# A change to a kernel

A Trainium2 kernel in Tile. Each change is traced through the code before it is run; then its result is given, and at the end why.

## The inputs

From the reference program:

~~~python
D_MODEL = 1024
BATCH = 1
SEQ = 512
DEPTH = 2
DEC_BATCH = 8
DEC_SEQ = 1
PAST_LEN = 1024
PAGE_SIZE = 128
N_A_LAYERS = DEPTH // 2
N_B_LAYERS = DEPTH - N_A_LAYERS
HG_HEADS = 8
HG_DK = D_MODEL // HG_HEADS
HG_DV = D_MODEL // HG_HEADS
HG_CHUNK = 64
N_Q_HEADS = 16
N_KV_HEADS = 4
GROUP = N_Q_HEADS // N_KV_HEADS
HEAD_DIM = D_MODEL // N_Q_HEADS
WINDOW = 128
D_FF = 4 * D_MODEL
ROPE_THETA = 10000.0
EPS = 1e-6
ATTN_SCALE = 1.0 / math.sqrt(HEAD_DIM)
kernel_name = "yoco_hgrn2_swa_sink_decoder_step"
F32 = jnp.float32
_drawn_inputs = setup_inputs
def setup_inputs(seed: int = 0) -> dict:
    key = jax.random.key(seed)
    ks = jax.random.split(key, 32)
    n = lambda k, shape, s: jax.random.normal(k, shape, dtype=F32) * s
    D = D_MODEL
    return {
        "x_prompt": n(ks[0], (BATCH, SEQ, D), 1.0),
        "x_sample": n(ks[1], (DEC_BATCH, DEC_SEQ, D), 1.0),
        "c_prompt": n(ks[2], (BATCH, D), 1.0),
        "c_sample": n(ks[3], (DEC_BATCH, D), 1.0),
        "state_hgrn": n(ks[4], (N_A_LAYERS, DEC_BATCH, HG_HEADS, HG_DK, HG_DV), 0.3),
        "cache_k": n(ks[5], (DEC_BATCH, WINDOW, N_KV_HEADS, HEAD_DIM), 1.0),
        "cache_v": n(ks[6], (DEC_BATCH, WINDOW, N_KV_HEADS, HEAD_DIM), 1.0),
        "w_ada": n(ks[7], (DEPTH, D, 6 * D), 0.5 * D ** -0.5),
        "b_ada": n(ks[8], (DEPTH, 6 * D), 0.02),
        "norm1_g": 1.0 + n(ks[9], (DEPTH, D), 0.02),
        "norm2_g": 1.0 + n(ks[10], (DEPTH, D), 0.02),
        "hg_w_in": n(ks[11], (N_A_LAYERS, D, 4 * D), D ** -0.5),
        "hg_w_out": n(ks[12], (N_A_LAYERS, D, D), D ** -0.5),
        "hg_lower_bounds": n(ks[13], (N_A_LAYERS, D), 0.1),
        "hg_gn_g": 1.0 + n(ks[14], (N_A_LAYERS, HG_DV), 0.02),
        "kv_w_ada": n(ks[15], (D, 2 * D), 0.5 * D ** -0.5),
        "kv_b_ada": n(ks[16], (2 * D,), 0.02),
        "kv_norm_g": 1.0 + n(ks[17], (D,), 0.02),
        "w_kv": n(ks[18], (D, 2 * N_KV_HEADS * HEAD_DIM), D ** -0.5),
        "k_norm_g": 1.0 + n(ks[19], (HEAD_DIM,), 0.02),
        "w_q": n(ks[20], (N_B_LAYERS, D, N_Q_HEADS * HEAD_DIM), D ** -0.5),
        "q_norm_g": 1.0 + n(ks[21], (N_B_LAYERS, HEAD_DIM), 0.02),
        "sinks": n(ks[22], (N_B_LAYERS, N_Q_HEADS), 0.5),
        "w_o": n(ks[23], (N_B_LAYERS, N_Q_HEADS * HEAD_DIM, D), (N_Q_HEADS * HEAD_DIM) ** -0.5),
        "w_up": n(ks[24], (DEPTH, D, D_FF), D ** -0.5),
        "w_down": n(ks[25], (DEPTH, D_FF, D), D_FF ** -0.5),
    }
def setup_inputs(seed=0):
    import zlib
    import numpy as np
    out = dict(_drawn_inputs(seed))
    spreads = {}
    factors = {'norm1_g': 2.794,
     'norm2_g': 4.55,
     'hg_gn_g': 8.0,
     'kv_norm_g': 8.929,
     'k_norm_g': 7.855,
     'q_norm_g': 64.0,
     'sinks': 64.0,
     'kv_b_ada': 2.837}
    for name, (base, spread) in spreads.items():
        noise = np.random.default_rng([zlib.crc32(name.encode()), seed]).standard_normal(out[name].shape)
        drawn = base * np.exp(spread * noise) if base else spread * noise
        out[name] = __import__('jax').numpy.asarray(drawn.astype(out[name].dtype))
    for name, factor in factors.items():
        out[name] = (out[name] * factor).astype(out[name].dtype)
    return out
~~~

## The kernel

This version passes the check below.

~~~python
from contextlib import ExitStack
import concourse.bass as bass
import concourse.tile as tile
from concourse import mybir
from concourse.masks import make_identity
from concourse._compat import with_exitstack
F32 = mybir.dt.float32
F32R = mybir.dt.float32r
U32 = mybir.dt.uint32
AF = mybir.ActivationFunctionType
ALU = mybir.AluOpType
AX = mybir.AxisListType
P = 128
D = 1024
KT = D // P
L = 512
NS = 8
T = L + NS
HEADS = 8
NB = L // P
FF = 4096
NQ, NKV, HD = 16, 4, 64
GROUP = NQ // NKV
EPS = 1e-6
SCALE = 0.125
LEVELS = (1, 2, 4, 8, 16)
WB = 4
PRIO = 400
HALVES = ((0, 256), (256, 520))
SH1, SC1, G1, SH2, SC2, G2 = range(6)
KVSH, KVSC = 12, 13
def _ap(base, offset, dims):
    return bass.AP(base.tensor, base.offset + offset, [list(base.ap[0])] + [list(d) for d in dims])
@with_exitstack
def yoco_kernel(ctx: ExitStack, tc: tile.TileContext, I, O, dbg=None):
    nc = tc.nc
    pe, dve, act, pool, sp = nc.tensor, nc.vector, nc.scalar, nc.gpsimd, nc.sync
    def open_pool(stack, name, bufs=1, psum=False):
        if psum:
            return stack.enter_context(tc.tile_pool(name=name, bufs=bufs, space=bass.MemoryType.PSUM))
        return stack.enter_context(tc.tile_pool(name=name, bufs=bufs))
    cst = open_pool(ctx, "cst")
    wp = open_pool(ctx, "wp", 2)
    actp = open_pool(ctx, "actp")
    tmp = open_pool(ctx, "tmp", 4)
    adas = {}
    mmp = open_pool(ctx, "mmp", 4, psum=True)
    psp = open_pool(ctx, "psp", 4, psum=True)
    def ps():
        return psp.tile([P, 512], F32, name="ps")
    def mmt():
        return mmp.tile([P, 512], F32, name="mm")
    def dump(name, ap):
        if dbg is not None and name in dbg:
            sp.dma_start(out=dbg[name], in_=ap)
    ident = cst.tile([P, P], F32, name="ident")
    make_identity(nc, ident)
    ones = cst.tile([P, P], F32, name="ones")
    pool.memset(ones, 1.0)
    X = cst.tile([P, KT, T], F32, name="X")
    MOD = cst.tile([P, 14, KT, 9], F32, name="MOD")
    cT = cst.tile([P, KT, 32], F32, name="cT")
    BT = cst.tile([P, 112], F32, name="BT")
    GT = cst.tile([P, 49], F32, name="GT")
    lbt = cst.tile([P, 2, KT], F32, name="lbt")
    acc = cst.tile([P, 5 * P], F32, name="acc")
    pool.memset(acc[:, T:], 0.0)
    pool.memset(cT, 0.0)
    expo = cst.tile([P, 8], F32, name="expo")
    pool.memset(expo, -0.5)
    N1 = [GT[:, 8 * l:8 * l + 8] for l in range(2)]
    N2 = [GT[:, 16 + 8 * l:24 + 8 * l] for l in range(2)]
    KVN = GT[:, 32:40]
    GN = GT[:, 48:49]
    def bc(ap, axis, n):
        a = ap.unsqueeze(axis)
        s = list(a.shape)
        s[axis] = n
        return a.broadcast_to(s)
    def ada(vec, half):
        if vec < 12:
            src = I["w_ada"][vec // 6, :, (vec % 6) * D + half * 512:(vec % 6) * D + half * 512 + 512]
        else:
            src = I["kv_w_ada"][:, (vec - 12) * D + half * 512:(vec - 12) * D + half * 512 + 512]
        src = src.rearrange("(r k p) f -> r p k f", p=P, k=4)
        acc_ps = ps()
        for r in range(2):
            wt = adas["p"].tile([P, 4, 512], F32, name="adaw")
            sp.dma_start(out=wt, in_=src[r])
            for kk in range(4):
                pe.matmul(acc_ps[32 * kk:32 * kk + 32, :], cT[:, 4 * r + kk, :], wt[:, kk, :],
                          start=(r == 0), stop=(r == 1))
        sb = tmp.tile([P, 512], F32, name="adasb", bufs=1)
        act.copy(sb, acc_ps)
        tp = ps()
        for t in range(4):
            pe.transpose(out=tp[:, t * P:(t + 1) * P], in_=sb[:, t * P:(t + 1) * P], identity=ident)
        red = tmp.tile([P, 4, 9], F32, name="adared", bufs=1)
        dve.tensor_reduce(red, tp.rearrange("p (t g j) -> p t j g", t=4, g=4)[:, :, 0:9, :], axis=AX.X, op=ALU.add)
        ks = slice(half * 4, half * 4 + 4)
        b = BT[:, vec * 8 + half * 4:vec * 8 + half * 4 + 4]
        dst = MOD[:, vec, ks, :]
        dve.tensor_tensor(dst, red, bc(b, 2, 9), ALU.add)
        g = {SC1: N1[0], SC2: N2[0], 6 + SC1: N1[1], 6 + SC2: N2[1], KVSC: KVN}.get(vec)
        if g is not None:
            dve.scalar_tensor_tensor(dst, dst, 1.0, bc(g[:, ks], 2, 9), ALU.add, ALU.mult)
    def square_acc(j, h):
        a, b = HALVES[h]
        if j == 0:
            act.activation(acc[:, a:b], X[:, 0, a:b], AF.Square)
        else:
            sq = tmp.tile([P, 264], F32, name="sq", tag="t")
            act.activation(sq[:, 0:b - a], X[:, j, a:b], AF.Square)
            dve.tensor_tensor(acc[:, a:b], acc[:, a:b], sq[:, 0:b - a], ALU.add)
    def rstd_bcast(h):
        a, b = HALVES[h]
        t0, nt = ((0, 2), (2, 3))[h]
        pm = ps()
        for t in range(nt):
            pe.matmul(pm[:, t:t + 1], acc[:, (t0 + t) * P:(t0 + t + 1) * P], ones[:, 0:1], start=True, stop=True)
        rs = tmp.tile([P, 2, 3], F32, name="rs", bufs=2)
        dve.tensor_scalar(rs[:, 0, 0:nt], pm[:, 0:nt], 1.0 / D, EPS, ALU.mult, ALU.add)
        pool.tensor_tensor(rs[:, 1, 0:nt], rs[:, 0, 0:nt], expo[:, 0:nt], ALU.pow)
        dg = tmp.tile([P, 3, P], F32, name="dg", bufs=1)
        dve.tensor_tensor(dg[:, 0:nt], bc(ident, 1, nt), bc(rs[:, 1, 0:nt], 2, P), ALU.mult)
        rb = ps()
        pe.matmul(rb[:, 0:b - a], ones, dg.rearrange("p a b -> p (a b)")[:, 0:b - a], start=True, stop=True)
        return rb[:, 0:b - a]
    def split_into(dst_hi, dst_lo, src, lo_eng=None):
        act.copy(dst_hi, src)
        (lo_eng or dve).tensor_tensor(dst_lo, src, dst_hi.bitcast(F32), ALU.subtract)
    def modulate(A, rb, h, va, vb):
        a = HALVES[h][0]
        for j in range(KT):
            t = tmp.tile([P, 264], F32, name="h0", tag="t")[:, 0:256]
            dve.scalar_tensor_tensor(t, X[:, j, a:a + 256], MOD[:, va, j, 8:9], rb[:, 0:256], ALU.mult, ALU.mult)
            hi = A[:, 0, j, a:a + 256]
            act.activation(hi, t, AF.Identity, bias=MOD[:, vb, j, 8:9])
            dve.scalar_tensor_tensor(A[:, 1, j, a:a + 256], t, MOD[:, vb, j, 8:9], hi.bitcast(F32),
                                     ALU.add, ALU.subtract)
            if h and j == 0:
                hs = tmp.tile([P, KT, NS], F32, name="hs", bufs=1)
                dve.tensor_tensor(hs, X[:, :, L:T], MOD[:, va, :, 0:NS], ALU.mult)
                dve.tensor_tensor(hs, hs, bc(rb[:, 256:264], 1, KT), ALU.mult)
                dve.tensor_tensor(hs, hs, MOD[:, vb, :, 0:NS], ALU.add)
                split_into(A[:, 0, :, L:T], A[:, 1, :, L:T], hs)
    def new_A():
        return actp.tile([P, 2, KT, T], F32R, name="A")
    def load_w(src):
        nk, cols = src.shape[0] // P, src.shape[1]
        raw = wp.tile([P, 2048], F32, name="wraw")[:, 0:nk * cols].rearrange("p (k f) -> p k f", k=nk)
        sp.dma_start(out=raw, in_=src.rearrange("(k p) f -> p k f", p=P))
        return raw
    def split_w(raw, lo_eng=None):
        nk, cols = raw.shape[1], raw.shape[2]
        w = wp.tile([P, 2, 1024], F32R, name="wsp", bufs=WB)[:, :, 0:nk * cols]
        w = w.rearrange("p s (k f) -> p s k f", k=nk)
        split_into(w[:, 0], w[:, 1], raw, lo_eng)
        return w
    def mm_half(w, A, h, k0=0):
        a, b = HALVES[h]
        nk = w.shape[2]
        m = mmt()
        for k in range(nk):
            for wi, ai in ((0, 0), (0, 1), (1, 0)):
                pe.matmul(m[:, 0:b - a], w[:, wi, k, :], A[:, ai, k0 + k, a:b],
                          start=(k == 0 and wi == 0 and ai == 0), stop=(k == nk - 1 and wi == 1))
        return m[:, 0:b - a]
    def residual(m, j, h, vg):
        a = HALVES[h][0]
        xv = X[:, j, a:a + 256]
        dve.scalar_tensor_tensor(xv, m[:, 0:256], MOD[:, vg, j, 8:9], xv, ALU.mult, ALU.add)
        if h:
            t = tmp.tile([P, NS], F32, name="xst")
            dve.tensor_tensor(t, m[:, 256:264], MOD[:, vg, j, 0:NS], ALU.mult)
            dve.tensor_tensor(X[:, j, L:T], X[:, j, L:T], t, ALU.add)
    def project(wsrc, A, vg, k0=0, nk=KT, by_half=False, lo_eng=None, after=None):
        for hs in (((0,), (1,)) if by_half else ((0, 1),)):
            for s in range(4):
                raw = load_w(wsrc[k0 * P:(k0 + nk) * P, s * 256:(s + 1) * 256])
                for f in range(2):
                    w = split_w(raw[:, :, f * P:(f + 1) * P], lo_eng)
                    for h in hs:
                        residual(mm_half(w, A, h, k0), 2 * s + f, h, vg)
                        if after:
                            after(2 * s + f, h)
    def mlp(l, A, up, fill, after):
        U = {}
        def up_chunk(c):
            u = up.tile([P, 2, KT, T], F32R, name="u")
            for s in range(4):
                raw = load_w(I["w_up"][l, :, c * D + s * 256:c * D + (s + 1) * 256])
                for f in range(2):
                    w = split_w(raw[:, :, f * P:(f + 1) * P])
                    j = 2 * s + f
                    for h in range(2):
                        a, b = HALVES[h]
                        m = mm_half(w, A, h)
                        r = tmp.tile([P, 264], F32, name="rl", tag="t")[:, 0:b - a]
                        act.activation(r, m, AF.Relu)
                        dve.tensor_tensor(r, r, r, ALU.mult)
                        split_into(u[:, 0, j, a:b], u[:, 1, j, a:b], r)
                if fill:
                    ada(*fill.pop(0))
            U[c] = u
        def down_chunk(c):
            project(I["w_down"][l, c * D:(c + 1) * D, :], U.pop(c), 6 * l + G2, by_half=(c == 3 and l == 0),
                    after=after if c == 3 else None)
        up_chunk(0)
        for c in range(1, 4):
            up_chunk(c)
            down_chunk(c - 1)
        down_chunk(3)
    stA = ctx.enter_context(ExitStack())
    adas["p"] = open_pool(stA, "adaA", 1)
    with ExitStack() as st:
        sup = open_pool(st, "sup")
        keep = adas["p"]
        adas["p"] = open_pool(st, "adaS", 5)
        C = sup.tile([72, P], F32, name="C")
        sp.dma_start(out=C[0:64, :], in_=I["c_sample"].rearrange("j (k p) -> (j k) p", p=P))
        sp.dma_start(out=C[64:72, :], in_=I["c_prompt"].rearrange("j (k p) -> (j k) p", p=P))
        sig = sup.tile([72, P], F32, name="sig")
        act.activation(sig, C, AF.Sigmoid)
        dve.tensor_tensor(sig, sig, C, ALU.mult)
        p0 = ps()
        pe.transpose(out=p0[:, 0:72], in_=sig, identity=ident[0:72, 0:72])
        dve.tensor_copy(cT[:, :, 0:9], p0[:, 0:72].rearrange("p (j k) -> p k j", k=KT))
        BR = sup.tile([112, P], F32, name="BR")
        sp.dma_start(out=BR[0:96, :], in_=I["b_ada"].rearrange("l (r p) -> (l r) p", p=P))
        sp.dma_start(out=BR[96:112, :], in_=I["kv_b_ada"].rearrange("(r p) -> r p", p=P))
        GR = sup.tile([49, P], F32, name="GR")
        for r0, n in ((0, "norm1_g"), (16, "norm2_g"), (40, "hg_lower_bounds"), (48, "hg_gn_g")):
            src = I[n].rearrange("l (r p) -> (l r) p", p=P)
            sp.dma_start(out=GR[r0:r0 + src.shape[0], :], in_=src)
        sp.dma_start(out=GR[32:40, :], in_=I["kv_norm_g"].rearrange("(r p) -> r p", p=P))
        p1 = ps()
        pe.transpose(out=p1[:, 0:112], in_=BR, identity=ident[0:112, 0:112])
        pe.transpose(out=p1[:, 112:161], in_=GR, identity=ident[0:49, 0:49])
        dve.tensor_copy(BT, p1[:, 0:112])
        dve.tensor_copy(GT, p1[:, 112:161])
        for v in (SH1, SC1):
            ada(v, 0)
        xs = sup.tile([NS, D], F32, name="xs")
        sp.dma_start(out=xs, in_=I["x_sample"].rearrange("b t d -> (b t) d"))
        xt = sup.tile([P, NB, D], F32, name="xt")
        for n in range(NB):
            sp.dma_start(out=xt[:, n, :], in_=I["x_prompt"][0, n * P:(n + 1) * P, :])
        p2 = ps()
        for j in range(KT):
            pe.transpose(out=p2[:, j * NS:(j + 1) * NS], in_=xs[:, j * P:(j + 1) * P], identity=ident[0:NS, 0:NS])
        dve.tensor_copy(X[:, :, L:T], p2[:, 0:64].rearrange("p (j s) -> p j s", s=NS))
        for j in range(KT):
            pj = ps()
            for n in range(NB):
                pe.transpose(out=pj[:, n * P:(n + 1) * P], in_=xt[:, n, j * P:(j + 1) * P], identity=ident)
            dve.tensor_copy(X[:, j, 0:L], pj)
            for h in range(2):
                square_acc(j, h)
        for v in (SH1, SC1):
            ada(v, 1)
        lraw = GT[:, 40:48]
        lm = sup.tile([P, 4, KT], F32, name="lm")
        dve.tensor_copy(lm[:, 0], lraw)
        dve.tensor_tensor(lm[:, 1], lraw, lm[:, 0], ALU.subtract)
        act.activation(lm[:, 1], lm[:, 1], AF.Exp)
        dve.reciprocal(lm[:, 2], lm[:, 1])
        dve.tensor_tensor(lm[:, 3], lm[:, 1], lm[:, 2], ALU.mult)
        dve.tensor_tensor(lbt[:, 0], lm[:, 3], lm[:, 3], ALU.subtract)
        dve.tensor_scalar(lbt[:, 1], lbt[:, 0], -1.0, 1.0, ALU.mult, ALU.add)
        adas["p"] = keep
    A = new_A()
    for h in range(2):
        modulate(A, rstd_bcast(h), h, SC1, SH1)
    dump("X0", X)
    with ExitStack() as st:
        hg = open_pool(st, "hg")
        hg2 = open_pool(st, "hg2", 2)
        o32 = hg.tile([P, HEADS, T], F32, name="o32")
        masks = hg.tile([P, len(LEVELS), P], F32, name="masks")
        sp.dma_start(out=masks, in_=I["hg_masks"].rearrange("l s t -> s l t"))
        masks_u = masks.bitcast(U32)
        dlt = hg.tile([P, 10], F32, name="dlt")
        sp.dma_start(out=dlt, in_=I["hg_delta"])
        smps = [hg.tile([P, 3, 4, 32], F32, name=f"smp{i}") for i in range(2)]
        for t in smps:
            pool.memset(t, 0.0)
        fss = [hg.tile([P, 2, NS], F32, name=f"fs{i}") for i in range(2)]
        win = I["hg_w_in"][0]
        def proj(grp, head, act_A):
            w = split_w(load_w(win[:, grp * D + head * P:grp * D + (head + 1) * P]), pool)
            for h in range(2):
                yield HALVES[h], mm_half(w, act_A, h)
        def proj_head(hd):
            KQ = hg2.tile([P, 2, T], F32, name="KQ")
            E = hg2.tile([P, 2, T], F32, name="E")
            V = hg2.tile([P, T], F32, name="V")
            pool.memset(E[:, 0, 0:L], 1.0)
            for (a, b), m in proj(1, hd, A):
                with tc.high_priority(offset=PRIO):
                    s = hg2.tile([P, 264], F32, name="sg")[:, 0:b - a]
                    act.activation(s, m, AF.Sigmoid)
                    dve.tensor_scalar(E[:, 1, a:b], s, lbt[:, 1, hd:hd + 1], lbt[:, 0, hd:hd + 1], ALU.mult, ALU.add)
                    dve.tensor_scalar(KQ[:, 0, a:b], E[:, 1, a:b], -1.0, 1.0, ALU.mult, ALU.add)
            for (a, b), m in proj(0, hd, A):
                with tc.high_priority(offset=PRIO):
                    s = hg2.tile([P, 264], F32, name="sg")[:, 0:b - a]
                    act.activation(s, m, AF.Sigmoid)
                    dve.tensor_tensor(KQ[:, 1, a:b], m, s, ALU.mult)
            for (a, b), m in proj(2, hd, A):
                with tc.high_priority(offset=PRIO):
                    act.copy(V[:, a:b], m)
            i, smp, fs = hd % 2, smps[hd // 2 % 2], fss[hd // 2 % 2]
            pool.tensor_copy(smp[:, 0:2, i, 0:NS], KQ[:, :, L:T])
            pool.tensor_copy(smp[:, 2, i, 0:NS], V[:, L:T])
            pool.tensor_copy(fs[:, i, :], E[:, 1, L:T])
            return KQ, E, V
        def gram(lhs, rhs):
            g = ps()
            for c in range(NB):
                pe.matmul(g[:, c * P:(c + 1) * P], lhs[:, c * P:(c + 1) * P], rhs[:, c * P:(c + 1) * P],
                          start=True, stop=True)
            return g.rearrange("p (c t) -> p c t", c=NB)
        def scan_head(h, KQ, E, V):
            att = hg2.tile([P, NB, P], F32, name="att")
            vT = ps()
            for c in range(NB):
                pe.transpose(out=vT[:, c * P:(c + 1) * P], in_=V[:, c * P:(c + 1) * P], identity=ident)
            vts = hg2.tile([P, L], F32, name="vts", bufs=1)
            act.copy(vts, vT)
            g = gram(KQ[:, 0, :], KQ[:, 1, :])
            dve.tensor_tensor(att, g, bc(ident, 1, NB), ALU.mult)
            big = {}
            for li, m in enumerate((1, 2, 4, 8, 16, 32, 64)):
                nb = L // (2 * m)
                dims = [[2 * m, nb], [T + m, 2], [1, m]]
                QK = hg2.tile([P, L], F32, name="QK", bufs=3)
                dve.tensor_tensor(_ap(QK, 0, [[2 * m, nb], [m, 2], [1, m]]), _ap(KQ, 0, dims), _ap(E, 0, dims), ALU.mult)
                tot = _ap(E, T + 2 * m - 1, [[2 * m, nb], [-m, 2], [0, m]])
                dve.tensor_tensor(_ap(E, 0, dims), _ap(E, 0, dims), tot, ALU.mult)
                if m <= 16:
                    g = gram(QK, QK)
                    dve.copy_predicated(att, bc(masks_u[:, li, :], 1, NB), g)
                else:
                    big[m] = QK
            g = ps()
            for c in range(NB):
                q = big[64][:, c * P:(c + 1) * P]
                pe.matmul(g[0:64, c * 64:(c + 1) * 64], q[:, 0:64], q[:, 64:128], start=True, stop=True)
            for c in range(NB):
                for b in range(2):
                    q = big[32][:, c * P + 64 * b:c * P + 64 * b + 64]
                    pe.matmul(g[64 * b:64 * b + 32, 256 + c * 32:256 + (c + 1) * 32], q[:, 0:32], q[:, 32:64],
                              start=True, stop=True)
            act.copy(att[0:64, :, 64:128], g[0:64, 0:256].rearrange("p (c t) -> p c t", c=NB))
            for b in range(2):
                act.copy(att[64 * b:64 * b + 32, :, 64 * b + 32:64 * b + 64],
                         g[64 * b:64 * b + 32, 256:384].rearrange("p (c t) -> p c t", c=NB))
            dve.tensor_tensor(KQ[:, :, 0:L], KQ[:, :, 0:L], E[:, :, 0:L], ALU.mult)
            kT = ps()
            for c in range(NB):
                pe.transpose(out=kT[:, c * P:(c + 1) * P], in_=KQ[:, 0, c * P:(c + 1) * P], identity=ident)
            kts = hg2.tile([P, L], F32, name="kts", bufs=1)
            act.copy(kts, kT)
            kv = ps()
            for c in range(NB):
                pe.matmul(kv[:, c * P:(c + 1) * P], kts[:, c * P:(c + 1) * P], vts[:, c * P:(c + 1) * P],
                          start=True, stop=True)
            S = hg2.tile([P, NB, P], F32, name="S", bufs=1)
            act.copy(S[:, 0], kv[:, 0:P])
            for c in range(1, NB):
                dve.scalar_tensor_tensor(S[:, c], S[:, c - 1], E[:, 1, c * P + P - 1:c * P + P], kv[:, c * P:(c + 1) * P],
                                         ALU.mult, ALU.add)
            sp.dma_start(out=O["hg_p"][0, 0, h], in_=S[:, NB - 1])
            po = ps()
            for c in range(NB):
                cs = slice(c * P, (c + 1) * P)
                pe.matmul(po[:, cs], att[:, c, :], vts[:, cs], start=True, stop=(c == 0))
                if c:
                    pe.matmul(po[:, cs], KQ[:, 1, cs], S[:, c - 1], start=False, stop=True)
            sq = hg2.tile([P, NB, P], F32, name="osq", bufs=1)
            act.activation(sq, po.rearrange("p (c v) -> p c v", c=NB), AF.Square)
            ms = hg2.tile([P, NB], F32, name="oms")
            dve.tensor_reduce(ms, sq, axis=AX.X, op=ALU.add)
            dve.tensor_scalar(ms, ms, 1.0 / P, EPS, ALU.mult, ALU.add)
            pool.tensor_tensor(ms, ms, expo[:, 0:NB], ALU.pow)
            dve.tensor_tensor(sq, po.rearrange("p (c v) -> p c v", c=NB), bc(ms, 2, P), ALU.mult)
            pt = ps()
            for c in range(NB):
                pe.transpose(out=pt[:, c * P:(c + 1) * P], in_=sq[:, c, :], identity=ident)
            act.activation(o32[:, h, 0:L], pt, AF.Copy, scale=GN)
        def sample_pair(p):
            smp, fs = smps[p % 2], fss[p % 2]
            S = hg.tile([P, 2, NS, P], F32, name="Ss")
            for i in range(2):
                sp.dma_start(out=S[:, i], in_=I["state_hgrn"][0, :, 2 * p + i].rearrange("b d v -> d b v"))
            tp = ps()
            pe.transpose(out=tp[:, 0:P], in_=smp[:, 0].rearrange("p a b -> p (a b)"), identity=ident)
            pe.transpose(out=tp[:, P:2 * P], in_=smp[:, 2].rearrange("p a b -> p (a b)"), identity=ident)
            kT = hg2.tile([P, 2, P], F32, name="skT", bufs=1)
            dve.tensor_tensor(kT, bc(tp[:, 0:P], 1, 2), bc(dlt[:, 8:10], 2, P), ALU.mult)
            vx = hg2.tile([P, NS, P], F32, name="vx", bufs=1)
            dve.tensor_tensor(vx, bc(tp[:, P:2 * P], 1, NS), bc(dlt[:, 0:8], 2, P), ALU.mult)
            for i in range(2):
                pool.tensor_tensor(S[:, i], S[:, i], bc(fs[:, i], 2, P), ALU.mult)
                for b in range(2):
                    kv = ps()
                    pe.matmul(kv, kT[:, i, :], vx[:, 4 * b:4 * b + 4, :], start=True, stop=True)
                    sv = S[:, i, 4 * b:4 * b + 4, :]
                    dve.tensor_tensor(sv, sv, kv.rearrange("p (b v) -> p b v", b=4), ALU.add)
                sp.dma_start(out=O["hg_s"][0, :, 2 * p + i].rearrange("b d v -> d b v"), in_=S[:, i])
            oo = hg2.tile([P, NS, P], F32, name="vx", bufs=1)[0:64]
            for b in range(2):
                po = ps()
                for i in range(2):
                    pe.matmul(po[32 * i:32 * i + 32, :], smp[:, 1, i, :], S[:, i, 4 * b:4 * b + 4, :], start=True, stop=True)
                dve.tensor_tensor(oo[:, 4 * b:4 * b + 4, :], po[0:64, :].rearrange("p (b v) -> p b v", b=4),
                                  bc(dlt[0:64, 4 * b:4 * b + 4], 2, P), ALU.mult)
            od = hg2.tile([64, P], F32, name="od", bufs=1)
            dve.tensor_reduce(od, oo.rearrange("p b v -> p v b"), axis=AX.X, op=ALU.add)
            sq = hg2.tile([64, P], F32, name="odq", bufs=1)
            ms = hg2.tile([64, 1], F32, name="odm")
            act.activation(sq, od, AF.Square, accum_out=ms)
            dve.tensor_scalar(ms, ms, 1.0 / P, EPS, ALU.mult, ALU.add)
            pool.tensor_tensor(ms, ms, expo[0:64, 0:1], ALU.pow)
            dve.tensor_scalar(od, od, ms, None, ALU.mult)
            pt = ps()
            pe.transpose(out=pt[:, 0:64], in_=od, identity=ident[0:64, 0:64])
            act.activation(o32[:, 2 * p:2 * p + 2, L:T], pt[:, 0:64].rearrange("p (i r) -> p i r", i=2)[:, :, 0:NS],
                           AF.Copy, scale=GN)
        fillA = [(v, h) for v in (G1, SH2, SC2) for h in range(2)]
        for hd in range(HEADS):
            c = proj_head(hd)
            scan_head(hd, *c)
            if hd % 2:
                sample_pair(hd // 2)
            if hd > 1:
                ada(*fillA.pop(0))
        dump("o32", o32)
        for hd in range(HEADS):
            for (a, b), m in proj(3, hd, A):
                s = hg2.tile([P, 264], F32, name="sg")[:, 0:b - a]
                act.activation(s, m, AF.Sigmoid)
                dve.tensor_tensor(s, m, s, ALU.mult)
                pool.tensor_tensor(o32[:, hd, a:b], o32[:, hd, a:b], s, ALU.mult)
        A = new_A()
        for j in range(HEADS):
            split_into(A[:, 0, j, :], A[:, 1, j, :], o32[:, j, :])
        project(I["hg_w_out"][0], A, G1, by_half=True, after=square_acc)
    stA.close()
    dump("X1", X)
    with ExitStack() as st:
        up = open_pool(st, "up0", 2)
        adas["p"] = open_pool(st, "adaB", 2)
        A = new_A()
        for h in range(2):
            modulate(A, rstd_bcast(h), h, SC2, SH2)
        fill = [(v, h) for v in (G2, KVSC, KVSH, 6 + SC1, 6 + SH1, 6 + G1, 6 + SC2, 6 + SH2) for h in range(2)]
        mlp(0, A, up, fill, square_acc)
        for h in range(2):
            ada(6 + G2, h)
    dump("X2", X)
    with ExitStack() as st:
        at = open_pool(st, "at")
        at2 = open_pool(st, "at2", 2)
        A = new_A()
        A2 = at.tile([P, 2, KT, T], F32R, name="A2")
        for h in range(2):
            rb = rstd_bcast(h)
            modulate(A, rb, h, KVSC, KVSH)
            modulate(A2, rb, h, 6 + SC1, 6 + SH1)
        rope = at.tile([P, 2, 2, 5, HD], F32, name="rope")
        sp.dma_start(out=rope[:, 0], in_=I["rope"].rearrange("c (n p) d -> p c n d", p=P))
        amask = at.tile([P, 3, P], F32, name="amask")
        sp.dma_start(out=amask, in_=I["att_masks"].rearrange("c s t -> s c t"))
        gkq = at.tile([P, 2, HD], F32, name="gkq")
        sp.dma_start(out=gkq[:, 0], in_=I["k_norm_g"].partition_broadcast(P))
        sp.dma_start(out=gkq[:, 1], in_=I["q_norm_g"][0].partition_broadcast(P))
        snk = at.tile([P, NQ], F32, name="snk")
        sp.dma_start(out=snk, in_=I["sinks"][0].partition_broadcast(P))
        H2 = HD // 2
        for c in (1, 0):
            g = gkq[:, c]
            pool.tensor_tensor(rope[:, c, 0], rope[:, 0, 0], bc(g, 1, 5), ALU.mult)
            for z in range(2):
                pool.tensor_tensor(rope[:, c, 1, :, z * H2:(z + 1) * H2], rope[:, 0, 1, :, z * H2:(z + 1) * H2],
                                   bc(g[:, (1 - z) * H2:(2 - z) * H2], 1, 5), ALU.mult)
        def head_rms(src, nr, tag):
            s3 = src.rearrange("p (h d) -> p h d", d=HD)
            sq = at2.tile([P, 256], F32, name="hsq", bufs=1)
            sqv = sq[0:nr].rearrange("p (h d) -> p h d", d=HD)
            act.activation(sqv, s3, AF.Square)
            ms = at2.tile([P, 4], F32, name=tag, bufs=4)
            m = ms[0:nr]
            dve.tensor_reduce(m, sqv, axis=AX.X, op=ALU.add)
            dve.tensor_scalar(m, m, 1.0 / HD, EPS, ALU.mult, ALU.add)
            pool.tensor_tensor(m, m, expo[0:nr, 0:4], ALU.pow)
            return m
        def rotate(src, nr, which, n, dst):
            s3 = src.rearrange("p (h d) -> p h d", d=HD)
            sw = at2.tile([P, 256], F32, name="hsw", bufs=1)[0:nr]
            dve.tensor_tensor(sw.rearrange("p (h c d) -> p h c d", c=2, d=H2),
                              _ap(src, H2, [[HD, 4], [-H2, 2], [1, H2]]),
                              bc(rope[0:nr, which, 1, n].rearrange("p (c d) -> p c d", c=2), 1, 4), ALU.mult)
            dve.tensor_tensor(dst, s3, bc(rope[0:nr, which, 0, n], 1, 4), ALU.mult)
            pool.tensor_tensor(dst, dst, sw.rearrange("p (h d) -> p h d", d=HD), ALU.add)
        def load_tok_w(src):
            raw = load_w(src)
            return [split_w(raw[:, 4 * q:4 * q + 4]) for q in range(2)]
        def tok_proj(A, w, n):
            nr = P if n < NB else NS
            cs = slice(n * P, n * P + nr)
            m = ps()
            for k in range(KT):
                for ai, wi in ((0, 0), (0, 1), (1, 0)):
                    pe.matmul(m[0:nr, 0:256], A[:, ai, k, cs], w[k // 4][:, wi, k % 4, :],
                              start=(k == 0 and ai == 0 and wi == 0), stop=(k == KT - 1 and ai == 1))
            return m[0:nr, 0:256]
        Kt = at.tile([P, 5, NKV, HD], F32, name="Kt")
        Vt = at.tile([P, 5, NKV, HD], F32, name="Vt")
        for half in range(2):
            w = load_tok_w(I["w_kv"][:, half * 256:(half + 1) * 256])
            for n in range(5):
                nr = P if n < NB else NS
                m = tok_proj(A, w, n)
                if half:
                    act.copy(Vt[0:nr, n], m.rearrange("p (h d) -> p h d", d=HD))
                else:
                    rs = head_rms(m, nr, "krs")
                    rotate(m, nr, 0, n, Kt[0:nr, n])
                    pool.tensor_tensor(Kt[0:nr, n], Kt[0:nr, n], bc(rs, 2, HD), ALU.mult)
        sp.dma_start(out=O["k_p"][0], in_=Kt[:, 3])
        sp.dma_start(out=O["v_p"][0], in_=Vt[:, 3])
        dump("Kt", Kt)
        dump("Vt", Vt)
        A = new_A()
        kzs = [at.tile([P, 2, 2, L], F32R, name=f"kz{i}") for i in range(2)]
        for kz in kzs:
            pool.memset(kz.bitcast(F32), 0.0)
        def keys(kvh):
            kz = kzs[kvh % 2]
            tp = ps()
            for n in range(NB):
                kd = at2.tile([P, 2, HD], F32, name="kd", bufs=1)
                pool.tensor_copy(kd, bc(Kt[:, n, kvh], 1, 2))
                pe.transpose(out=tp[:, n * P:(n + 1) * P], in_=kd.rearrange("p a d -> p (a d)"), identity=ident)
            for e in range(2):
                r = slice(64 * e, 64 * e + 64)
                split_into(kz[r, 0, e], kz[r, 1, e], tp[r, :])
        def queries(kvh, n, w):
            m = tok_proj(A2, w, n)
            rs = head_rms(m, P, "qrs")
            qt = at2.tile([P, GROUP, HD], F32, name="qt")
            rotate(m, P, 1, n, qt)
            return rs, qt
        def scores(kvh, n, rs, qt):
            kz = kzs[kvh % 2]
            tp = ps()
            for hp in range(2):
                pe.transpose(out=tp[:, hp * P:(hp + 1) * P], in_=qt[:, 2 * hp:2 * hp + 2].rearrange("p a d -> p (a d)"),
                             identity=ident)
            qT = at2.tile([P, 2, 256], F32R, name="qT")
            split_into(qT[:, 0], qT[:, 1], tp[:, 0:256])
            sc = at2.tile([P, GROUP, P], F32, name="sc")
            k0 = max(0, n - 1) * P
            wd = (n + 1) * P - k0
            for hp in range(2):
                gv = mmt()[:, 0:2 * wd].rearrange("p (e t) -> p e t", e=2)
                for i, (qi, ki) in enumerate(((0, 0), (0, 1), (1, 0))):
                    pe.matmul(gv, qT[:, qi, hp * P:(hp + 1) * P], kz[:, ki, :, k0:k0 + wd],
                              start=(i == 0), stop=(i == 2))
                sv = sc[:, 2 * hp:2 * hp + 2, :]
                if n:
                    act.copy(sv, gv[:, :, P:2 * P])
                    dve.copy_predicated(sv, bc(amask[:, 0].bitcast(U32), 1, 2), gv[:, :, 0:P])
                else:
                    dve.tensor_tensor(sv, gv, bc(amask[:, 2], 1, 2), ALU.add)
            hs = slice(GROUP * kvh, GROUP * (kvh + 1))
            mx = at2.tile([P, 5, GROUP], F32, name="mx", bufs=3)
            dve.tensor_scalar(mx[:, 4], rs, SCALE, None, ALU.mult)
            dve.reduce_max(mx[:, 0], sc, axis=AX.X)
            dve.tensor_tensor(mx[:, 0], mx[:, 0], mx[:, 4], ALU.mult)
            dve.tensor_tensor(mx[:, 0], mx[:, 0], snk[:, hs], ALU.max)
            dve.tensor_scalar(mx[:, 1], mx[:, 0], -1.0, None, ALU.mult)
            dve.tensor_tensor(mx[:, 2], snk[:, hs], mx[:, 0], ALU.subtract)
            act.activation(mx[:, 2], mx[:, 2], AF.Exp)
            for h in range(GROUP):
                act.activation(sc[:, h], sc[:, h], AF.Exp, scale=mx[:, 4, h:h + 1], bias=mx[:, 1, h:h + 1],
                               accum_out=mx[:, 3, h:h + 1])
            dve.tensor_tensor(mx[:, 3], mx[:, 3], mx[:, 2], ALU.add)
            dve.reciprocal(mx[:, 3], mx[:, 3])
            pool.tensor_tensor(sc, sc, bc(mx[:, 3], 2, P), ALU.mult)
            return sc
        def values(kvh, n, sc):
            pt = ps()
            for h in range(GROUP):
                pe.transpose(out=pt[:, h * P:(h + 1) * P], in_=sc[:, h], identity=ident)
            ptv = pt.rearrange("p (h t) -> p h t", h=GROUP)
            pc = at2.tile([P, 2, GROUP, P], F32, name="pc")
            dve.tensor_tensor(pc[:, 1], ptv, bc(amask[:, 1], 1, GROUP), ALU.mult)
            if n:
                dve.tensor_tensor(pc[:, 0], ptv, pc[:, 1], ALU.subtract)
            po = ps()
            for e in range(2):
                for b in ((0, 1) if n else (1,)):
                    pe.matmul(po[64 * e:64 * e + 64, 0:256], Vt[:, n - 1 + b, kvh, :], pc[:, b, e::2, :],
                              start=(b == 0 or n == 0), stop=(b == 1))
            pov = po[:, 0:256].rearrange("p (g t) -> p g t", g=2)
            ts = slice(n * P, (n + 1) * P)
            split_into(A[:, 0, 2 * kvh:2 * kvh + 2, ts], A[:, 1, 2 * kvh:2 * kvh + 2, ts], pov)
        qz = at.tile([P, NS, 32], F32, name="qz")
        pool.memset(qz, 0.0)
        snks = at.tile([P, 2], F32, name="snks")
        pool.memset(snks, 0.0)
        for b4 in range(4):
            sp.dma_start(out=snks[32 * b4:32 * b4 + 8, :], in_=I["sinks"][0].rearrange("(v r) -> r v", r=8))
        def sample_attention(kvp, qs):
            hs = slice(2 * kvp, 2 * kvp + 2)
            def window(cache, new, out):
                dst = at.tile([P, NS, P], F32, name="win")
                sp.dma_start(out=dst[0:P - 1].rearrange("p b (h d) -> p b h d", h=2),
                             in_=I[cache].rearrange("b j h d -> j b h d")[1:P, :, hs])
                sp.dma_start(out=dst[P - 1:P], in_=new[0:NS, 4, hs].rearrange("p h d -> p (h d)"))
                sp.dma_start(out=O[out].rearrange("b j h d -> j b h d")[:, :, hs],
                             in_=dst.rearrange("p b (h d) -> p b h d", h=2))
                return dst
            Ks = window("cache_k", Kt, "k_s")
            tp = ps()
            for g in range(GROUP):
                pe.transpose(out=tp[:, g * NS:(g + 1) * NS], in_=qs[:, g].rearrange("p c d -> p (c d)"),
                             identity=ident[0:NS, 0:NS])
            for c in range(2):
                r = slice(64 * c, 64 * c + 64)
                act.copy(qz[r, :, 4 * c:4 * c + 4], tp[r, 0:32].rearrange("p (g b) -> p b g", b=NS))
            sc = at2.tile([P, 4, P], F32, name="sc")[:, 0:2]
            g = ps()
            for bq in range(2):
                kT = ps()
                for b4 in range(4):
                    pe.transpose(out=kT[:, b4 * P:(b4 + 1) * P], in_=Ks[:, 4 * bq + b4, :], identity=ident)
                kTs = at2.tile([P, 4, P], F32, name="sc")
                act.copy(kTs, kT.rearrange("p (b t) -> p b t", b=4))
                for b4 in range(4):
                    pe.matmul(g[32 * b4:32 * b4 + 32, bq * P:(bq + 1) * P], qz[:, 4 * bq + b4, :], kTs[:, b4, :],
                              start=True, stop=True)
            act.copy(sc, g[:, 0:2 * P].rearrange("p (s t) -> p s t", s=2))
            mx = at2.tile([P, 4, 2], F32, name="smx")
            sk = snks[:, kvp:kvp + 1].broadcast_to([P, 2])
            dve.reduce_max(mx[:, 0], sc, axis=AX.X)
            dve.scalar_tensor_tensor(mx[:, 0], mx[:, 0], SCALE, sk, ALU.mult, ALU.max)
            dve.tensor_scalar(mx[:, 1], mx[:, 0], -1.0, None, ALU.mult)
            dve.tensor_tensor(mx[:, 2], sk, mx[:, 0], ALU.subtract)
            act.activation(mx[:, 2], mx[:, 2], AF.Exp)
            for h in range(2):
                act.activation(sc[:, h], sc[:, h], AF.Exp, scale=SCALE, bias=mx[:, 1, h:h + 1],
                               accum_out=mx[:, 3, h:h + 1])
            dve.tensor_tensor(mx[:, 3], mx[:, 3], mx[:, 2], ALU.add)
            dve.reciprocal(mx[:, 3], mx[:, 3])
            dve.tensor_tensor(sc, sc, bc(mx[:, 3], 2, P), ALU.mult)
            pt = ps()
            for h in range(2):
                pe.transpose(out=pt[:, h * P:(h + 1) * P], in_=sc[:, h], identity=ident)
            Vs = window("cache_v", Vt, "v_s")
            pts = at2.tile([P, 4, P], F32, name="sc")[:, 0:2]
            act.copy(pts, pt[:, 0:2 * P].rearrange("p (s t) -> p s t", s=2))
            po = ps()
            pov = po[:, 0:32].rearrange("p (f b) -> p f b", b=NS)
            for b in range(NS):
                for c in range(2):
                    col = 32 * (b % 4) + 4 * c
                    for e in range(2):
                        pe.matmul(pov[64 * e:64 * e + 64, 2 * c:2 * c + 2, b], Vs[:, b, c * HD:(c + 1) * HD],
                                  pts[:, b // 4, col + e:col + 4:2], start=True, stop=True)
            fs = slice(4 * kvp, 4 * kvp + 4)
            split_into(A[:, 0, fs, L:T], A[:, 1, fs, L:T], pov)
        def sample_queries(kvh, w, qs):
            m = tok_proj(A2, w, 4)
            rs = head_rms(m, NS, "qrs")
            t = at2.tile([P, GROUP, HD], F32, name="qt")[0:NS]
            rotate(m, NS, 1, 4, t)
            pool.tensor_tensor(qs[:, :, kvh % 2, :], t, bc(rs, 2, HD), ALU.mult)
        steps = [(kvh, n) for kvh in range(NKV) for n in range(NB)]
        q, p = {}, {}
        for i in range(len(steps) + 2):
            if i < len(steps):
                kvh, n = steps[i]
                if n == 0:
                    w = load_tok_w(I["w_q"][0, :, kvh * 256:(kvh + 1) * 256])
                    keys(kvh)
                    if kvh % 2 == 0:
                        qs = at.tile([NS, GROUP, 2, HD], F32, name="qs")
                q[i] = queries(kvh, n, w)
                if n == NB - 1:
                    sample_queries(kvh, w, qs)
            if 1 <= i <= len(steps):
                p[i - 1] = scores(*steps[i - 1], *q.pop(i - 1))
            if i >= 2:
                values(*steps[i - 2], p.pop(i - 2))
            if i < len(steps) and n == NB - 1 and kvh % 2:
                sample_attention(kvh // 2, qs)
        project(I["w_o"][0], A, 6 + G1, 0, 6)
        project(I["w_o"][0], A, 6 + G1, 6, 2, by_half=True, after=square_acc)
    dump("X3", X)
    with ExitStack() as st:
        up = open_pool(st, "up1", 2)
        yp = open_pool(st, "yp", 2)
        A = new_A()
        for h in range(2):
            modulate(A, rstd_bcast(h), h, 6 + SC2, 6 + SH2)
        ypr = O["y_p"][0].rearrange("(n p) d -> p n d", p=P)
        ysr = O["y_s"].rearrange("b t d -> (b t) d")
        def store(j, h):
            t = ps()
            y = yp.tile([P, 2, P], F32, name="y")
            for n in range(2):
                pe.transpose(out=t[:, n * P:(n + 1) * P], in_=X[:, j, (2 * h + n) * P:(2 * h + n + 1) * P], identity=ident)
            act.copy(y, t[:, 0:256].rearrange("p (n f) -> p n f", n=2))
            sp.dma_start(out=ypr[:, 2 * h:2 * h + 2, j * P:(j + 1) * P], in_=y)
            if h:
                pe.transpose(out=t[0:NS, 256:384], in_=X[:, j, L:T], identity=ident)
                ys = yp.tile([NS, P], F32, name="ys")
                act.copy(ys, t[0:NS, 256:384])
                sp.dma_start(out=ysr[:, j * P:(j + 1) * P], in_=ys)
        mlp(1, A, up, [], store)
_INS = ['x_prompt', 'x_sample', 'c_prompt', 'c_sample', 'state_hgrn', 'cache_k', 'cache_v',
        'w_ada', 'b_ada', 'norm1_g', 'norm2_g', 'hg_w_in', 'hg_w_out', 'hg_lower_bounds', 'hg_gn_g',
        'kv_w_ada', 'kv_b_ada', 'kv_norm_g', 'w_kv', 'k_norm_g', 'w_q', 'q_norm_g', 'sinks', 'w_o',
        'w_up', 'w_down']
_OUTS = [('y_p', (1, 512, 1024)), ('y_s', (8, 1, 1024)), ('hg_p', (1, 1, 8, 128, 128)),
         ('k_p', (1, 128, 4, 64)), ('v_p', (1, 128, 4, 64)), ('hg_s', (1, 8, 8, 128, 128)),
         ('k_s', (8, 128, 4, 64)), ('v_s', (8, 128, 4, 64))]
def _constants():
    import numpy as np
    f = np.float32
    i = np.arange(P)
    masks = np.stack([(i[:, None] // (2 * m) == i[None, :] // (2 * m)) & (i[:, None] % (2 * m) < m)
                      & (i[None, :] % (2 * m) >= m) for m in LEVELS]).astype(f)
    delta = np.zeros((P, 10), f)
    for r in range(P):
        if r % 32 < 8:
            delta[r, r % 32] = 1.0
            if r < 64:
                delta[r, 8 + r // 32] = 1.0
    half = HD // 2
    inv = f(10000.0) ** (-np.arange(half, dtype=f) / f(half))
    pos = np.concatenate([np.arange(L), np.full(P, 1024)]).astype(f)
    ang = pos[:, None] * inv[None, :]
    cos, sin = np.cos(ang), np.sin(ang)
    rope = np.stack([np.concatenate([cos, cos], 1), np.concatenate([-sin, sin], 1)]).astype(f)
    prev = (i[None, :] > i[:, None]).astype(f)
    cur = (i[:, None] <= i[None, :]).astype(f)
    neg = np.where(i[None, :] <= i[:, None], f(0), f(-1e30)).astype(f)
    return {"hg_masks": masks, "hg_delta": delta, "rope": rope, "att_masks": np.stack([prev, cur, neg])}
def kernel(**inputs):
    import numpy as _np
    import concourse.bacc as _bacc
    import concourse.tile as _tile
    from concourse import mybir as _mybir
    from concourse.bass_utils import run_bass_kernel_spmd as _run
    nc = _bacc.Bacc("TRN2", target_bir_lowering=False, num_devices=1)
    arrays, I, O = {}, {}, {}
    data = {n: _np.ascontiguousarray(inputs[n]) for n in _INS}
    data.update(_constants())
    for name, a in data.items():
        arrays[f"in_{name}_dram"] = a
        I[name] = nc.dram_tensor(f"in_{name}_dram", a.shape, _mybir.dt.from_np(a.dtype), kind="ExternalInput").ap()
    for name, shape in _OUTS:
        O[name] = nc.dram_tensor(f"out_{name}_dram", shape, F32, kind="ExternalOutput").ap()
    with _tile.TileContext(nc) as tc:
        yoco_kernel(tc, I, O)
    r = _run(nc, [arrays], core_ids=[0])
    return tuple(r.results[0][f"out_{name}_dram"] for name, _ in _OUTS)
~~~

## The check

Each version is built for the chip and then run in the instruction-level simulator with its race detector on. The run must end, and the outputs must be finite and agree with the reference within bounds. A version can fail by a data race, a semaphore race, a deadlock, NaN or inf, wrong values, a read of memory that it has not written, or a refusal by the build. The simulator fills memory that was never written with NaN and refuses most reads of bytes that still belong to an earlier tile. Tile gives a tile its slot at its first write; tiles of one tag take their slots in the order in which the code first writes them, while other ready work may be reordered; a deadlock over slots is found when the kernel is built.

## Change 1, to the kernel above

~~~diff
--- before.py
+++ after.py
@@ -41,7 +41,6 @@
         return stack.enter_context(tc.tile_pool(name=name, bufs=bufs))
     cst = open_pool(ctx, "cst")
     wp = open_pool(ctx, "wp", 2)
-    actp = open_pool(ctx, "actp")
     tmp = open_pool(ctx, "tmp", 4)
     adas = {}
     mmp = open_pool(ctx, "mmp", 4, psum=True)
@@ -58,6 +57,7 @@
     ones = cst.tile([P, P], F32, name="ones")
     pool.memset(ones, 1.0)
     X = cst.tile([P, KT, T], F32, name="X")
+    A = cst.tile([P, 2, KT, T], F32R, name="A")
     MOD = cst.tile([P, 14, KT, 9], F32, name="MOD")
     cT = cst.tile([P, KT, 32], F32, name="cT")
     BT = cst.tile([P, 112], F32, name="BT")
@@ -144,8 +144,8 @@
                 dve.tensor_tensor(hs, hs, bc(rb[:, 256:264], 1, KT), ALU.mult)
                 dve.tensor_tensor(hs, hs, MOD[:, vb, :, 0:NS], ALU.add)
                 split_into(A[:, 0, :, L:T], A[:, 1, :, L:T], hs)
-    def new_A():
-        return actp.tile([P, 2, KT, T], F32R, name="A")
+    def norm_modulate(h, va, vb):
+        modulate(A, rstd_bcast(h), h, va, vb)
     def load_w(src):
         nk, cols = src.shape[0] // P, src.shape[1]
         raw = wp.tile([P, 2048], F32, name="wraw")[:, 0:nk * cols].rearrange("p (k f) -> p k f", k=nk)
@@ -174,7 +174,7 @@
             t = tmp.tile([P, NS], F32, name="xst")
             dve.tensor_tensor(t, m[:, 256:264], MOD[:, vg, j, 0:NS], ALU.mult)
             dve.tensor_tensor(X[:, j, L:T], X[:, j, L:T], t, ALU.add)
-    def project(wsrc, A, vg, k0=0, nk=KT, by_half=False, lo_eng=None, after=None):
+    def project(wsrc, A, vg, k0=0, nk=KT, by_half=False, lo_eng=None, after=None, done=None):
         for hs in (((0,), (1,)) if by_half else ((0, 1),)):
             for s in range(4):
                 raw = load_w(wsrc[k0 * P:(k0 + nk) * P, s * 256:(s + 1) * 256])
@@ -184,7 +184,9 @@
                         residual(mm_half(w, A, h, k0), 2 * s + f, h, vg)
                         if after:
                             after(2 * s + f, h)
-    def mlp(l, A, up, fill, after):
+            if done:
+                done(hs[-1])
+    def mlp(l, up, fill, after, done=None):
         U = {}
         def up_chunk(c):
             u = up.tile([P, 2, KT, T], F32R, name="u")
@@ -205,7 +207,7 @@
             U[c] = u
         def down_chunk(c):
             project(I["w_down"][l, c * D:(c + 1) * D, :], U.pop(c), 6 * l + G2, by_half=(c == 3 and l == 0),
-                    after=after if c == 3 else None)
+                    after=after if c == 3 else None, done=done if c == 3 else None)
         up_chunk(0)
         for c in range(1, 4):
             up_chunk(c)
@@ -269,9 +271,8 @@
         dve.tensor_tensor(lbt[:, 0], lm[:, 3], lm[:, 3], ALU.subtract)
         dve.tensor_scalar(lbt[:, 1], lbt[:, 0], -1.0, 1.0, ALU.mult, ALU.add)
         adas["p"] = keep
-    A = new_A()
     for h in range(2):
-        modulate(A, rstd_bcast(h), h, SC1, SH1)
+        norm_modulate(h, SC1, SH1)
     dump("X0", X)
     with ExitStack() as st:
         hg = open_pool(st, "hg")
@@ -443,32 +444,27 @@
                 act.activation(s, m, AF.Sigmoid)
                 dve.tensor_tensor(s, m, s, ALU.mult)
                 pool.tensor_tensor(o32[:, hd, a:b], o32[:, hd, a:b], s, ALU.mult)
-        A = new_A()
         for j in range(HEADS):
             split_into(A[:, 0, j, :], A[:, 1, j, :], o32[:, j, :])
-        project(I["hg_w_out"][0], A, G1, by_half=True, after=square_acc)
+        project(I["hg_w_out"][0], A, G1, by_half=True, after=square_acc, done=lambda h: norm_modulate(h, SC2, SH2))
     stA.close()
     dump("X1", X)
+    rbs = cst.tile([P, T], F32, name="rbs")
     with ExitStack() as st:
         up = open_pool(st, "up0", 2)
         adas["p"] = open_pool(st, "adaB", 2)
-        A = new_A()
-        for h in range(2):
-            modulate(A, rstd_bcast(h), h, SC2, SH2)
-        fill = [(v, h) for v in (G2, KVSC, KVSH, 6 + SC1, 6 + SH1, 6 + G1, 6 + SC2, 6 + SH2) for h in range(2)]
-        mlp(0, A, up, fill, square_acc)
-        for h in range(2):
-            ada(6 + G2, h)
+        fill = [(v, h) for v in (G2, KVSC, KVSH, 6 + SC1, 6 + SH1, 6 + G1, 6 + SC2, 6 + SH2, 6 + G2) for h in range(2)]
+        def kv_norm(h):
+            a, b = HALVES[h]
+            rb = rstd_bcast(h)
+            act.copy(rbs[:, a:b], rb)
+            modulate(A, rb, h, KVSC, KVSH)
+        mlp(0, up, fill, square_acc, kv_norm)
     dump("X2", X)
     with ExitStack() as st:
         at = open_pool(st, "at")
         at2 = open_pool(st, "at2", 2)
-        A = new_A()
         A2 = at.tile([P, 2, KT, T], F32R, name="A2")
-        for h in range(2):
-            rb = rstd_bcast(h)
-            modulate(A, rb, h, KVSC, KVSH)
-            modulate(A2, rb, h, 6 + SC1, 6 + SH1)
         rope = at.tile([P, 2, 2, 5, HD], F32, name="rope")
         sp.dma_start(out=rope[:, 0], in_=I["rope"].rearrange("c (n p) d -> p c n d", p=P))
         amask = at.tile([P, 3, P], F32, name="amask")
@@ -533,7 +529,8 @@
         sp.dma_start(out=O["v_p"][0], in_=Vt[:, 3])
         dump("Kt", Kt)
         dump("Vt", Vt)
-        A = new_A()
+        for h in range(2):
+            modulate(A2, rbs[:, HALVES[h][0]:HALVES[h][1]], h, 6 + SC1, 6 + SH1)
         kzs = [at.tile([P, 2, 2, L], F32R, name=f"kz{i}") for i in range(2)]
         for kz in kzs:
             pool.memset(kz.bitcast(F32), 0.0)
@@ -699,14 +696,12 @@
             if i < len(steps) and n == NB - 1 and kvh % 2:
                 sample_attention(kvh // 2, qs)
         project(I["w_o"][0], A, 6 + G1, 0, 6)
-        project(I["w_o"][0], A, 6 + G1, 6, 2, by_half=True, after=square_acc)
+        project(I["w_o"][0], A, 6 + G1, 6, 2, by_half=True, after=square_acc,
+                done=lambda h: norm_modulate(h, 6 + SC2, 6 + SH2))
     dump("X3", X)
     with ExitStack() as st:
         up = open_pool(st, "up1", 2)
         yp = open_pool(st, "yp", 2)
-        A = new_A()
-        for h in range(2):
-            modulate(A, rstd_bcast(h), h, 6 + SC2, 6 + SH2)
         ypr = O["y_p"][0].rearrange("(n p) d -> p n d", p=P)
         ysr = O["y_s"].rearrange("b t d -> (b t) d")
         def store(j, h):
@@ -721,7 +716,7 @@
                 ys = yp.tile([NS, P], F32, name="ys")
                 act.copy(ys, t[0:NS, 256:384])
                 sp.dma_start(out=ysr[:, j * P:(j + 1) * P], in_=ys)
-        mlp(1, A, up, [], store)
+        mlp(1, up, [], store)
 _INS = ['x_prompt', 'x_sample', 'c_prompt', 'c_sample', 'state_hgrn', 'cache_k', 'cache_v',
         'w_ada', 'b_ada', 'norm1_g', 'norm2_g', 'hg_w_in', 'hg_w_out', 'hg_lower_bounds', 'hg_gn_g',
         'kv_w_ada', 'kv_b_ada', 'kv_norm_g', 'w_kv', 'k_norm_g', 'w_q', 'q_norm_g', 'sinks', 'w_o',
~~~

### Trace

1. The diff in order.
 - `actp` and `new_A` go. One `A` [P,2,KT,T] F32R is placed in `cst`.
 - `norm_modulate` wraps `modulate(A, rstd_bcast(h), ...)`.
 - `project` and `mlp` gain `done`, called after each `hs` group.
 - The first norm and `hg_w_out` use the shared `A`; SC2/SH2 modulation moves into `done`.
 - A new tile `rbs` [P,T] F32 is added to `cst` after `stA.close()`.
 - `fill` gains `6 + G2` twice, and the loop `ada(6 + G2, h)` is removed.
 - `kv_norm` copies `rb` to `rbs` and modulates `A`. `A2` is modulated from `rbs` after the K/V projection.
 - `w_o` gets `done` with 6+SC2, 6+SH2, and `mlp(1)` drops its own norm.

2. Does `done(0)` overwrite columns of `A` still to be read? In `hg_w_out`, `by_half=True` gives groups (0,) and (1,). The first trip reads `A[:, ai, k, 0:256]`, and `done(0)` then writes 0:256. The second trip reads 256:520 only, and `done(1)` writes 256:512 plus L:T afterwards. The halves are disjoint, and Tile tracks RAW and WAR on the tile. The overwrite is harmless.

3. Are `acc` and the modulation vectors ready there? `after=square_acc` runs for j=0..7 of the half before `done`. For h=1, `rstd_bcast` reads `acc[:, 256:640]`, whose tail from 520 was memset. SC2/SH2 come from `fillA`, whose six entries are popped at hd=2..7. All are written.

4. Chunk 3 of `mlp(0)`: `up_chunk(3)` precedes `down_chunk(3)`, so the last read of the normed `A` is traced before `kv_norm(0)` writes it. KVSC and KVSH sit at fill positions 2..5, so they are popped in chunks 0 and 1. This closes.

5. `rb` is a PSUM tile read by `act.copy(rbs[:, a:b], rb)` and then by `modulate`. For h=0 it has 256 columns, for h=1 264; `rbs` takes 0:256 and 256:520. Later `rbs[:, HALVES[h][0]:HALVES[h][1]]` gives the same widths, so `rb[:, 256:264]` exists for h=1. ScalarE reads PSUM legally and VectorE reads SBUF legally. The tag `ps` has four slots, and no other `ps()` tile is requested inside `modulate`.

6. Does the attention phase still read the right `A`? K/V `tok_proj(A, w, n)` reads the KV-modulated `A`. `values` writes `A` later, after every K/V read in program order. `A2` is written before `queries`. The last `w_o` project has nk=2 and by_half; `A` columns 0:256 are finished for all k before `done(0)`, because the 0..5 pass came earlier. This closes too.

7. Who writes `MOD[:, 11]` (6 + G2)? `if fill: ada(*fill.pop(0))` sits at the level of `for f`, inside `for s in range(4)`. Pops are 4 per chunk × 4 chunks = 16. The old list had 8 × 2 = 16 entries and used them all. The new list has 9 × 2 = 18. The last two, (11, 0) and (11, 1), stay in the list. `mlp(1, up, [], store)` supplies an empty list, and the old loop that computed them is gone. `residual` in `mlp(1)` reads `MOD[:, vg, j, 8:9]` with vg = 6·1+5 = 11, and no line has written it. Every schedule reads never-written bytes. This holds if the build succeeds.

8. Space. `A` moves with equal size, while `rbs` adds 520×4 = 2080 B per partition for the whole lifetime of `cst`. Bytes are padded to 32.
 - cst: ident 512, ones 512, X 16640, A 33280, MOD 4032, cT 1024, BT 448, GT 224, lbt 64, acc 2560, expo 32, rbs 2080 = 61408.
 - wp: 2×8192 + 4×8192 = 49152.
 - tmp: adasb 2048, adared 160, t 4224, rs 64, dg 1536, hs 256, xst 128 = 8416.
 - Common total: 118976.

9. Phases on top of 118976.
 - Setup: adaA 8192, adaS 40960, sup 22656, giving 190784.
 - HGRN: adaA 8192, hg 30656, hg2 47616, giving 205440.
 - MLP 0: 66560 + 16384, giving 201920.
 - Attention `at`: A2 33280, rope 5120, amask 1536, gkq 512, snk 64, Kt and Vt 10240, kz 16384, qz 1024, snks 32, win 4096, qs 2048 = 74336.
 - Attention `at2`: hsq 1024, krs 128, qrs 128, hsw 1024, kd 512, qt 2048, qT 4096, sc 4096, mx 288, pc 8192, smx 64 = 21600.
 - Attention total: 214912.

10. The Trainium skill's SBUF page gives 224 KiB active less 16 KiB of descriptor scratch, about 208 KiB = 212992 B. The attention phase exceeds that by 1920 B. The old code came to 214912 − 2080 = 212832, which is 160 B under, so the count agrees with a passing kernel. The attention pools are open together with `cst`, `wp` and `tmp`, and nothing in the hunk shrinks any of them. `adaA` is closed by then and is already left out of the sum.

11. Weighing. The half-wise overwrites of `A` are ordered. Two faults remain. `MOD[:, 11]` is unwritten and would surface only in the simulator's last MLP. The attention phase is 1920 B over the space for pools, which the build meets first. The forecast is a refusal by the build for lack of SBUF; should the true limit be slightly higher, the unwritten gate gives NaN or an unwritten read.

Verdict before the run: the build refuses it (chance of passing: 2 in 100).

### Result

The version was refused by the build.

~~~text
ValueError: Not enough space for pool "at2" with 21.09375 kb per partition, max_allocated=0 in MemoryType.SB. There was 19.0625 kb per partition left
  Pool allocated at kernel.py:41
  line 765, in kernel: yoco_kernel(tc, I, O)
~~~

## Trying a fix

Steps 8 to 10 found this: `at2` needs 21.09375 kb, 19.0625 kb remain, and the missing 2080 B equal `rbs`. `acc` is free between `rstd_bcast` and the next `square_acc`, so it can hold `rb`. Step 7's unwritten `MOD[:, 11]` needs the leftover `fill` entries drained.

~~~diff
--- before.py
+++ after.py
@@ -213,4 +213,6 @@
             up_chunk(c)
             down_chunk(c - 1)
+        while fill:
+            ada(*fill.pop(0))
         down_chunk(3)
     stA = ctx.enter_context(ExitStack())
@@ -450,5 +452,4 @@
     stA.close()
     dump("X1", X)
-    rbs = cst.tile([P, T], F32, name="rbs")
     with ExitStack() as st:
         up = open_pool(st, "up0", 2)
@@ -458,5 +459,5 @@
             a, b = HALVES[h]
             rb = rstd_bcast(h)
-            act.copy(rbs[:, a:b], rb)
+            act.copy(acc[:, a:b], rb)
             modulate(A, rb, h, KVSC, KVSH)
         mlp(0, up, fill, square_acc, kv_norm)
@@ -531,5 +532,5 @@
         dump("Vt", Vt)
         for h in range(2):
-            modulate(A2, rbs[:, HALVES[h][0]:HALVES[h][1]], h, 6 + SC1, 6 + SH1)
+            modulate(A2, acc[:, HALVES[h][0]:HALVES[h][1]], h, 6 + SC1, 6 + SH1)
         kzs = [at.tile([P, 2, 2, L], F32R, name=f"kz{i}") for i in range(2)]
         for kz in kzs:
~~~

Removing `rbs` leaves exactly 21600 B for `at2`, the layout total of the passing kernel. The halves of `acc` are disjoint, its tail stays zero, and `square_acc` overwrites it in `w_o` only after `A2` is modulated. The drain writes both halves of `MOD[:, 11]` while `adaB` is open. The risks are the zero space margin and a fault the build hid; both look small. Chance of passing: 90 in 100.

The patched version passed the check.

The run confirms the space cure: without `rbs` the pools fit and the build goes through. The 19.0625 kb left and the missing 2080 B come from the message: steps 8 to 10 found the size of `at2` and the overflow, but put the overflow at 1920 B. It does not test the drain alone, nor was the patched version run on a chip. The patch cures the fault for the check and keeps the change's rearrangement. The two `6 + G2` entries, which change 1 never popped, are issued together after `up_chunk(3)`.

## Why change 1 failed

The deciding rule is the builder's space check, given by the message: a pool must fit beside every pool still open, and `cst` stays open for the whole kernel. Before the change `rb` was read straight from PSUM and needed no SBUF copy, and the attention phase fitted with nothing to spare. Moving `A` from `actp` to `cst` costs nothing, since it is 33280 B either way.

The second fault falls under the check's rule on memory never written. The loop `ada(6 + G2, h)` had protected `MOD[:, 11]`.

On a chip. The build refuses this version, so no program exists and nothing reaches a chip.

The trace in hindsight. The forecast was right, by the true cause: steps 8 to 10 decided it.

Step 10 is false in two figures. "exceeds that by 1920 B" should be 2080 B (21600 − 19520). "which is 160 B under" should be 0, an exact fit. The trace's tile sums recount correctly. The 160 B lies between its assumed 212992 B and the 212832 B that the message implies (193312 + 19520). The printed code does not explain it. Step 11 repeats "1920 B over".

The second fault, `MOD[:, 11]` never written (16 pops, 18 entries, step 7), is sound by the code, but no run showed it: the build stopped first. The patched version does not have it, since `while fill:` pops the last two entries before `down_chunk(3)`.

To carry over. When a change adds a tile to a pool, sum in bytes the pools that are open together with it, in the phase where that sum is largest. An exact fit still passes, but a small margin under an assumed limit is not proved until the builder's own limit is known.
